# A change to a kernel

A Trainium2 kernel in Tile. Each change is traced through the code before it is run; then its result is given, and at the end why.

## The inputs

From the reference program:

~~~python
D_MODEL = 1024
BATCH = 1
SEQ = 256
DEPTH = 2
N_MIXERS = 2
N_LAYERS_A = (DEPTH + 1) // 2
N_LAYERS_B = DEPTH // 2
A_HEADS = 4
A_QK_DIM = D_MODEL // (2 * A_HEADS)
A_V_DIM = D_MODEL // A_HEADS
A_CHUNK = 128
A_HQ = A_HEADS * A_QK_DIM
A_HV = A_HEADS * A_V_DIM
A_IN_COLS = 2 * A_HQ + 2 * A_HV + 2 * A_HEADS
B_HEADS = 8
B_HEAD_DIM = D_MODEL // (2 * B_HEADS)
B_V_DIM = 2 * B_HEAD_DIM
B_ROT_DIM = B_HEAD_DIM // 4
ROPE_THETA = 500000.0
Q_BLOCK = 128
B_IN_COLS = 3 * D_MODEL
N_EXPERTS = 16
N_GROUPS = 4
EXPERTS_PER_GROUP = N_EXPERTS // N_GROUPS
TOP_K = 2
D_EXPERT = 512
MOE_BLOCK = 128
EPS = 1e-6
GRID_W = 64
CTX_LEN = 256
HEAD_DIM = 64
A_Q_HEADS = 6
A_KV_HEADS = 2
B_HEADS_2 = 6
C_GROUPS = 4
C_WIDTH = C_GROUPS * HEAD_DIM
A_Q_W = A_Q_HEADS * HEAD_DIM
A_KV_W = A_KV_HEADS * HEAD_DIM
B_W = B_HEADS_2 * HEAD_DIM
Q_W = A_Q_W + B_W
KV_W = 2 * A_KV_W + 2 * B_W
MIX_W = A_Q_W + B_W + C_WIDTH
PROJ_W = Q_W + KV_W + 3 * C_WIDTH
WIN_R = 8
WIN_C = 16
CONV_W = 3
def setup_inputs(seed=0):
    out = dict(first_inputs(seed))
    for name, value in second_inputs(seed + 1).items():
        if name != "x":
            out[name + "_2"] = value
    return out
def setup_inputs(seed=0):
    import zlib
    import numpy as np
    out = dict(_drawn_inputs(seed))
    spreads = {}
    factors = {'a_h_norm': 3.263,
     'b_q_norm': 8.0,
     'b_k_norm': 8.0,
     'b_lam_k1': 2.794,
     'b_lam_k2': 3.74,
     'b_o_norm': 3.922,
     'b_ada_2': 2.9,
     'qk_g_2': 8.0,
     'rpb_2': 31.209}
    for name, (base, spread) in spreads.items():
        noise = np.random.default_rng([zlib.crc32(name.encode()), seed]).standard_normal(out[name].shape)
        drawn = base * np.exp(spread * noise) if base else spread * noise
        out[name] = __import__('jax').numpy.asarray(drawn.astype(out[name].dtype))
    for name, factor in factors.items():
        out[name] = (out[name] * factor).astype(out[name].dtype)
    return out
~~~

## The kernel

This version passes the check below. Parts that the changes do not touch are left out, as marked.

~~~python
import math
from contextlib import ExitStack, contextmanager
from itertools import chain, islice
import numpy as np
import concourse.bass as bass
import concourse.tile as tile
from concourse import mybir
F32 = mybir.dt.float32
F32R = mybir.dt.float32r
I32 = mybir.dt.int32
AF = mybir.ActivationFunctionType
ALU = mybir.AluOpType
AX = mybir.AxisListType
PSUM = bass.MemoryType.PSUM
D = 1024
KT = 8
S = 256
EPS = 1e-6
NEG = -1e30
NF = 22
GROUPS = (8, 7, 7)
ADA_FIRST = 2
NRAW = 2
PIECE = 512
# ... lines 25 to 39 stand in the diff
        self.parts, self.at, self.n = [], {}, 0
    def add(self, name, a):
        a = np.asarray(a)
        a = a.reshape(a.shape[0], -1)
        self.at[name] = (self.n, self.n + a.shape[1])
        self.n += a.shape[1]
        self.parts.append(a)
    def array(self):
        return np.ascontiguousarray(np.concatenate(self.parts, axis=1))
def shape_constants():
    c, c1 = Cols(), Cols()
    p = np.arange(128)
    f = np.arange(128)
    z = lambda m, big: np.where(m, 0.0, big).astype(np.float32)
    c.add("ident", np.eye(128, dtype=np.float32))
    c.add("ones", np.ones((128, 128), np.float32))
    c1.add("le", (p[:, None] <= f[None, :]).astype(np.float32))
    c1.add("lt", (p[:, None] < f[None, :]).astype(np.float32))
    c1.add("causal_qk", z(p[:, None] >= f[None, :], NEG))
    c1.add("causal_kq", np.concatenate([z(p[:, None] <= f[None, :], NEG), np.zeros((128, 128), np.float32)], 1))
    c.add("swap16", (p[:, None] == (f[None, :] ^ 16)).astype(np.float32))
    d = f % 64
    c1.add("swap8", ((p[:, None] == (f[None, :] ^ 8)) & (d[None, :] < 16)).astype(np.float32))
    c.add("half", np.stack([p < 64, p >= 64], 1).astype(np.float32))
    pos = np.arange(S, dtype=np.int32)
    freq = (np.float32(1.0) / (np.float32(10000.0) ** (np.arange(16, dtype=np.float32) / np.float32(16)))).astype(np.float32)
    ang = np.stack([(pos // 64).astype(np.float32)[:, None] * freq,
                    (pos % 64).astype(np.float32)[:, None] * freq], axis=1)
    cs, sn = np.cos(ang).astype(np.float32), np.sin(ang).astype(np.float32)
    dd = p % 64
    ax, hf, fr = dd // 32, (dd // 16) % 2, dd % 16
    c.add("cos2", cs[:, ax, fr].T)
    c.add("sin2", (sn[:, ax, fr] * np.where(hf == 0, -1.0, 1.0)[None, :]).T.astype(np.float32))
    inv = (np.float32(500000.0) ** (-np.arange(0, 16, 2, dtype=np.float32) / np.float32(16))).astype(np.float32)
    c1.add("inv_freq", np.where(dd < 16, inv[dd % 8], 0.0).astype(np.float32)[:, None])
    c1.add("rope_sign", np.where(dd < 8, -1.0, 1.0).astype(np.float32)[:, None])
    c1.add("slot_row", np.broadcast_to(np.arange(352, dtype=np.float32), (128, 352)))
    tie = np.arange(15, -1, -1, dtype=np.float32)
    tie[list(FIRST)] += 1e5 * np.arange(len(FIRST), 0, -1, dtype=np.float32)
    c1.add("tie16", np.broadcast_to(tie, (128, 16)))
    c1.add("sum4", (p[:, None] % 32 == np.arange(2)[None, :]).astype(np.float32))
    c1.add("point5", np.full((128, 1), 0.5, np.float32))
    c1.add("caps", np.broadcast_to(np.array(CAPS, np.float32), (128, 16)))
    c1.add("prio4", np.broadcast_to(np.array([4, 3, 2, 1], np.float32), (128, 4)))
    col = np.arange(64)
    lo = np.clip(col - 8, 0, 48)
    win = (col[None, :] >= lo[:, None]) & (col[None, :] < lo[:, None] + 16)
    c.add("window_up", z(np.tile(win, (2, 4)), -NEG))
    return c, c1
def ktiles(w):
    k, n = w.shape
    return w.reshape(k // 128, 128, n)
def still_tiles(w):
    *lead, k, n = w.shape
# ... lines 94 to 106 left out
def lay_out(inp):
    g = {k: np.asarray(v) for k, v in inp.items()}
    A = {}
    A["xT"] = np.ascontiguousarray(g["x"][0].reshape(S, KT, 128).transpose(2, 1, 0))
# ... lines 111 to 113 left out
    for l in range(2):
        v.add(f"norm1_{l}", vec_cols(g["norm1"][l]))
        v.add(f"norm2_{l}", vec_cols(g["norm2"][l]))
        v.add(f"b_ada_{l}", vec_cols(g["b_ada"][l]))
        v.add(f"b_ada2_{l}", vec_cols(g["b_ada_2"][l]))
        for i in range(6):
            v.add(f"g_{l}_{i}", vec_cols(g["norm_g_2"][l, i]))
        for i in range(2):
            v.add(f"qk_{l}_{i}", vec_cols(np.tile(g["qk_g_2"][l, i], 2)))
        for i in range(3):
            v.add(f"conv_{l}_{i}", vec_cols(g["conv_w_2"][l, i]))
# ... lines 125 to 135 left out
    A["rows"] = r.array()
# ... lines 137 to 174 left out
class Kernel:
    def __init__(self, ctx, tc, A, vat, rat, cat, cat1):
        self.ctx, self.tc, self.nc, self.A = ctx, tc, tc.nc, A
        nc = self.nc
        self.cp = ctx.enter_context(tc.tile_pool(name="cp", bufs=1))
# ... lines 180 to 182 left out
        self.xT = self.cp.tile([128, KT, 2 * S], F32, name="xT")
# ... lines 184 to 189 left out
    def load_first(self, pool):
        nc, A = self.nc, self.A
        self.rows = pool.tile([128, self.nr], F32, name="rows")
        self.consts1 = pool.tile([128, self.ncst1], F32, name="consts1")
        nc.sync.dma_start(self.vecs, A["vecs"])
        nc.sync.dma_start(self.xT[:, :, :S], A["xT"])
    def load_second(self, pool):
# ... lines 197 to 199 left out
        r = A["rows"]
        nc.sync.dma_start(self.rows, bass.AP(tensor=r.tensor, offset=r.offset, ap=[[0, 128], [1, self.nr]]))
        self.wr = pool.tile([128, KT, 16], F32, name="wr")
        nc.sync.dma_start(self.wr, A["w_router"])
    def v(self, name):
        a, b = self.vat[name]
        return self.vecs[:, a:b]
    def r(self, name):
        a, b = self.rat[name]
        return self.rows[:, a:b]
# ... lines 210 to 217 left out
    def tp(self, shape=(128, 512)):
        return self.ps.tile(list(shape), F32, tag="tp", name="tp", bufs=self.banks[1])
    def st(self, shape=(128, 512)):
        return self.ps.tile(list(shape), F32, tag="st", name="st", bufs=self.banks[2])
    class Ring:
        def __init__(self, nc, pool, name, width, n_raw, n_parts):
            self.nc, self.pool, self.name, self.width, self.n_raw, self.n_parts = nc, pool, name, width, n_raw, n_parts
            self.spare = []
        def raw(self, src):
            a, b = src.shape[1:]
            t = self.spare.pop(0) if self.spare else self.pool.tile([128, self.width], F32, tag=self.name + "raw", name="raw", bufs=self.n_raw)
            t = t[:, :a * b]
            self.last = self.nc.sync.dma_start(t.rearrange("p (a b) -> p a b", a=a), src)
            return t
        def loads(self, src):
            a, b = src.shape[1:]
            per = max(1, self.width // b)
            for i in range(0, a, per):
                yield self.raw(src[:, i:min(a, i + per)])
        def pieces(self, src):
            a, b = src.shape[1:]
            per = max(1, self.width // b)
            for i in range(0, a, per):
                piece = src[:, i:min(a, i + per)]
                parts = [self.parts() for _ in range(0, piece.shape[1] * b, 1024)]
                yield self.raw(piece), parts
        def parts(self):
            return [self.pool.tile([128, 1024], F32R, tag=self.name + n, name=n, bufs=self.n_parts) for n in ("hi", "lo")]
    @contextmanager
    def low(self):
        p = self.tc.cur_priority
        self.tc.cur_priority = p + LOW
        yield
        self.tc.cur_priority = p
    def split(self, hi, lo, src):
        self.nc.scalar.activation(hi, src, AF.Copy)
        self.nc.vector.tensor_sub(lo, src, hi)
    def split_sum(self, hi, lo, src, col, by_pool=False):
        nc = self.nc
        if by_pool:
            nc.scalar.activation(src, src, AF.Identity, bias=col)
            nc.scalar.activation(hi, src, AF.Copy)
            nc.gpsimd.tensor_sub(lo, src, hi)
        else:
            nc.scalar.activation(hi, src, AF.Identity, bias=col)
            nc.vector.scalar_tensor_tensor(lo, src, col, hi, op0=ALU.add, op1=ALU.subtract)
    def chunks(self, ring, src, step=128):
        out = []
        for raw, parts in ring.pieces(src):
            n = raw.shape[1]
            for c, (hi, lo) in zip(range(0, n, 1024), parts):
                m = min(n, c + 1024) - c
                self.nc.scalar.activation(hi[:, :m], raw[:, c:c + m], AF.Copy)
                for i in range(0, m, PIECE):
                    e = min(m, i + PIECE)
                    self.nc.vector.tensor_sub(lo[:, i:e], raw[:, c + i:c + e], hi[:, i:e])
# ... lines 274 to 283 left out
    def ws_weights(self, ring, src):
        per = ring.width // 1024
        for m in range(0, src.shape[0], per):
            w = self.chunks(ring, src[m:m + per].rearrange("m p k -> p m k"))
            for i in range(per):
                yield w[KT * i:KT * i + KT]
    def ws_tiles(self, ring, src, u, ns):
        for m, w in enumerate(self.ws_weights(ring, src)):
            out = self.mm()
            self.ws_one(out[:, :ns[m]], w, u, slice(0, ns[m]))
            yield m, out
# ... lines 295 to 326 left out
    def xs(self, k, s):
        return self.xT[:, k, s * S:s * S + S]
# ... lines 329 to 344 left out
    class Output:
# ... lines 346 to 350 left out
        def add(self, d, s):
            kern, nc = self.kern, self.kern.nc
            y = self.y(d, s)
            if d == 0:
                t = self.acc[s] = self.pool.tile([128, 3, S], F32, tag=f"acc{s}", name="acc", bufs=1)
            else:
                t = self.pool.tile([128, 3, S], F32, tag="pt", name="ysq", bufs=2)
            nc.scalar.activation(t[:, 0], y, AF.Square)
            nc.scalar.activation(t[:, 1], y, AF.Square, scale=self.gate(d, s))
            nc.vector.scalar_tensor_tensor(t[:, 2], y, self.gate(d, s), kern.xs(d, s), op0=ALU.mult, op1=ALU.mult)
            if 0 < d < KT - 1:
                (nc.vector if d == KT - 2 else nc.gpsimd).tensor_add(self.acc[s], self.acc[s], t)
            self.late.append(lambda: self.end(d, s, t))
# ... lines 364 to 379 left out
        def y(self, d, s):
            j = self.streams.index(s)
            return self.yT[:, d, j * S:j * S + S]
        def gate(self, d, s):
# ... lines 384 to 386 left out
        def rows(self, s):
# ... lines 388 to 400 left out
    def update(self, pool, u, s, out, gs, sh):
        nc = self.nc
        rb1, rb2 = out.rows(s)
        def add(k):
            if k < KT:
                t = pool.tile([128, S], F32, tag="xs", name="xs", bufs=self.xs_bufs)
                nc.vector.scalar_tensor_tensor(t, out.y(k, s), out.gate(k, s), rb1, op0=ALU.mult, op1=ALU.mult)
                (nc.gpsimd if k else nc.vector).tensor_add(self.xs(k, s), self.xs(k, s), t)
# ... lines 409 to 421 left out
    def fill(self, n=1):
        for _, f in self.filler[:n]:
            f()
        del self.filler[:n]
    def fill_after(self, ring, n):
        with self.tc.issue_after(ring.last.ins):
# ... lines 428 to 431 left out
    def cond(self, pool, i):
# ... lines 433 to 435 left out
        nc.sync.dma_start(t, bass.AP(tensor=c.tensor, offset=c.offset + i * D, ap=[[0, 128], [1, D]]))
        nc.scalar.activation(t, t, AF.Silu)
        return t
    def ada(self, pool, l, conds, w, bias, mod, per, by_pool, ring=None):
        nc = self.nc
        ns = len(conds)
        def piece(t0):
            t = t0
            for raw in (ring or self.fill_ring or self.ring).loads(w[t:t + per].rearrange("t p k -> p t k")):
                for b in range(raw.shape[1] // D):
                    rows = raw[:, b * D:b * D + D]
                    for s, c in enumerate(conds):
                        out = rows
                        if s < ns - 1:
                            out = pool.tile([128, D], F32, tag="pt", name="junk", bufs=2)
                        if by_pool(t):
                            nc.gpsimd.tensor_mul(out, rows, c)
                            nc.scalar.activation(out, out, AF.Copy, accum_out=mod[:, t, s:s + 1])
                        else:
                            nc.vector.scalar_tensor_tensor(out, rows, 1.0, c, op0=ALU.mult, op1=ALU.mult,
                                                           accum_out=mod[:, t, s:s + 1])
                    t += 1
            if t % 8 == 0:
                r = slice(t - 8, t)
                nc.gpsimd.tensor_add(mod[:, r], mod[:, r], bias[:, r, None].to_broadcast([128, 8, ns]))
        return [((l, t // 8), lambda t=t: piece(t)) for t in range(0, w.shape[0], per)]
    def ada2(self, pool, conds, l, ring, by_pool):
        return self.ada(pool, l, conds, self.A["w_ada2"][l], self.v(f"b_ada2_{l}"), self.mod2[l], 1, by_pool, ring)
    def ada_first(self, pool):
# ... lines 465 to 468 left out
        ring = self.Ring(nc, pool, "l", 1024, NRAW, 0)
        todo = list(range(8 * ADA_FIRST))
        raws = (ring.raw(self.A["w_ada2_first"][t:t + 1].rearrange("t p k -> p t k")) for t in tuple(todo))
        ahead = [next(raws) for _ in range(NRAW)]
        def some(st, c, n=2):
            now = todo[:n]
            del todo[:n]
            if now:
                n = len(now)
                ps = self.tp()
                for i in range(n):
                    w = ahead.pop(0)
                    ahead.extend(islice(raws, 1))
# ... lines 482 to 485 left out
                rows = pool.tile([128, 2, 128], F32, tag="grow", name="grow", bufs=1)[:, :n]
                nc.any.tensor_copy(rows.rearrange("p i m -> p (i m)"), ps[:, :n * 128])
                for i in range(n):
                    nc.tensor.matmul(st[:, c + 2 * i:c + 2 * i + 2], rows[:, i], self.k("sum4"), start=True, stop=True)
                t = slice(now[0], now[0] + n)
# ... lines 491 to 493 left out
    def ffn(self, ring, pool, l, i, us, out, home):
        nc, A = self.nc, self.A
        n = len(out.streams)
        yT = out.yT = pool.tile([128, KT, n * S], F32, tag="yT", name="yT", bufs=1)
        T = n * S
        whole, parts = [slice(0, T)], [slice(j * S, j * S + S) for j in range(n)]
        by_stream = us if len(us) == n else [(c, us[0][1][..., c]) for c in parts]
        f0 = 0
        for grp, nf in enumerate(GROUPS):
            last = f0 + nf == NF
            act = home[0].tile([128, nf, 2, T], F32R, tag=home[1], name="act", bufs=1)
            for fs in ([0, 1], *([f] for f in range(2, nf))) if grp == 0 else [[f] for f in range(nf)]:
                w = {f: self.chunks(ring, A["ffn_wi"][l, i, f0 + f].rearrange("p g k n -> p g (k n)")) for f in fs}
# ... lines 507 to 517 left out
                if not last and f0 + fs[0] >= 4 and fs[0] < nf - 2:
                    self.fill_after(ring, 2)
            for d0, nd in ((0, 2), (2, 2), (4, 4)) if last and n > 1 else ((0, 2), (2, 2), (4, 2), (6, 2)):
                if not last:
                    self.fill_after(ring, 3)
                w = []
                for d in range(d0, d0 + nd, 2):
                    w += self.chunks(ring, A["ffn_wo"][l, i][:, d:d + 2, f0:f0 + nf].rearrange("p d f n -> p d (f n)"))
                for c in (parts if nd == 4 else whole):
                    for d in range(d0, d0 + nd):
# ... lines 528 to 532 left out
                        y = yT[:, d, c]
# ... lines 534 to 568 left out
    def attend(self, pool, units):
        nc = self.nc
        def scores(q, k, nk, v, vcols, out, bias):
            ps = []
            for t in range(2):
                for h in range(2):
                    half = slice(64 * h, 64 * h + 64)
                    sc = self.mm()
                    nc.tensor.matmul(sc[:, :nk], q[half, t * 128:t * 128 + 128], k[half, :nk],
                                     start=True, stop=(bias is None))
                    if bias is not None:
                        nc.tensor.matmul(sc[:, :S], self.ident, bias[:, t, h], start=False, stop=True)
                    ps.append(self.softmax(pool, sc, nk))
            return ps
        def values(ps, q, k, nk, v, vcols, out, bias):
            n = nk // 128
            pts = [pool.tile([128, 4, S], F32, tag="pt", name="pt", bufs=2) for _ in range(2)]
# ... lines 586 to 606 left out
    def mix(self, ring, pool, l, u, out, u_home, proj_home):
        nc, A = self.nc, self.A
        T = 2 * S
        TQ = S * len(out.streams)
        ns = [T] + [TQ] * 5 + [TQ] * 3 + [T] * 3
        proj = proj_home[0].tile([128, sum(ns) + 4 * 512], F32, tag=proj_home[1], name="proj", bufs=1)
        at = [sum(ns[:m]) for m in range(13)]
# ... lines 614 to 616 left out
        bias = pool.tile([128, 2, 6, S], F32, tag="yT", name="bias", bufs=1)
# ... lines 618 to 626 left out
        weights = self.ws_weights(ring, A["w2_k"][l])
        w = [next(weights) for _ in range(4)]
        for c in (slice(0, S), slice(S, T)):
# ... lines 630 to 637 left out
        acc = [self.mm() for _ in range(4)]
        for c in range(0, KT, 4):
            w = self.chunks(ring, A["w2_v"][l, c:c + 4].rearrange("k p n -> p k n"), 512)
            for k in range(c, c + 4):
                hi, lo = w[k - c]
                for j in range(4):
                    js = slice(j * 128, j * 128 + 128)
# ... lines 645 to 652 left out
        for i in range(2):
            taps = [self.v(f"conv_{l}_{t}")[:, i:i + 1] for t in range(3)]
            x, z = (pool.tile([128, 2 * S], F32, tag="xn", name=n, bufs=2)[:, :TQ] for n in ("cx", "cz"))
            y = cv[i]
            ps = [self.mm()[:, :TQ] for _ in range(3)]
            for p in ps:
                self.ws_one(p, next(weights), u, slice(0, TQ))
                self.fill_after(ring, 1)
# ... lines 661 to 663 left out
            for s in range(0, TQ, S):
                a, b = slice(s, s + S - 1), slice(s + 1, s + S)
# ... lines 666 to 668 left out
        for m in range(6):
            n = TQ if m < 3 else T
            ps = self.mm()[:, :n]
            self.ws_one(ps, next(weights), u, slice(0, n))
            self.fill_after(ring, 1)
# ... lines 674 to 676 left out
        for s in range(TQ // S):
            c0 = slice(s * S, s * S + S)
            ks = slice(0, T) if s == 0 else slice(S, T)
# ... lines 680 to 688 left out
        out.yT = pool.tile([128, KT, TQ], F32, tag="yT", name="yT", bufs=1)
        weights = self.ws_weights(ring, A["w2_o"][l])
        parts = [slice(j * S, j * S + S) for j in range(TQ // S)]
        for d0, nd in ((0, 2), (2, 2), (4, 4)):
            w = [next(weights) for _ in range(nd)]
            for c in (parts if nd == 4 else [slice(0, TQ)]):
                for d in range(d0, d0 + nd):
# ... lines 696 to 698 left out
                    nc.any.tensor_copy(out.yT[:, d, c], py)
                    for s in out.streams[c.start // S:c.stop // S]:
                        out.add(d, s)
    def gate_cols(self, pool, mod, i, g, wres):
        nc = self.nc
        t = pool.tile([128, KT, 2], F32, tag="gate", name="gate", bufs=2)
        nc.vector.tensor_scalar(t, mod[:, (i + 2) * 8:(i + 3) * 8], wres, None, op0=ALU.mult)
        nc.vector.tensor_mul(t, t, g[:, :, None].to_broadcast([128, KT, 2]))
        return t
    def second_block(self, pool, result):
        nc, A = self.nc, self.A
        conds = self.conds2
        self.ring = ring = self.Ring(nc, pool, "w", 1024, 5, 4)
        low = self.Ring(nc, pool, "l", 1024, 2, 0)
# ... lines 713 to 720 left out
        lat = right.enter_context(self.tc.tile_pool(name="lat", bufs=1, side="right", reuse_waits="tile"))
        big = dict(act=pool)
        def enter(n, s, out):
# ... lines 724 to 726 left out
            mod = self.mod2[l]
            if n not in us:
                if n == 1:
                    right.close()
                    self.early.close()
                    big["u"] = self.ctx.enter_context(self.tc.tile_pool(name="u", bufs=1, side="right", reuse_waits="tile"))
                self.need(l, i + 1)
                gs = self.scale_cols(pool, mod[:, (i + 1) * 8:(i + 2) * 8], self.v(f"g_{l}_{gi}"), 2, "gs")
# ... lines 735 to 738 left out
            gs, u, _ = us[n]
            self.update(pool, u[s], s, out, gs[:, :, s], mod[:, i * 8:(i + 1) * 8, s])
        u0 = self.start(pool, lat, 0)
        for n, (l, i, gi) in enumerate(subs):
            def gate(l=l, i=i, gi=gi):
                self.need(l, i + 2)
                return self.gate_cols(pool, self.mod2[l], i, self.v(f"g_{l}_{gi + 1}"), 1.0 if i == 3 else 0.5)
            last = self.Output(self, pool, streams[n], gate, x2, lambda o, s, n=n: enter(n + 1, s, o))
            a, b = tags[place[n]], tags[1 - place[n]]
            inputs = [(slice(0, S * len(streams[n])), us[n][2])] if n else [(slice(S, 2 * S), self.u_ctx), (slice(0, S), u0)]
            if i == 3:
                self.mix(ring, pool, l, us[n][2], last, (big[a], a), (big[b], b))
            else:
                self.ffn(ring, pool, l, i // 6, inputs, last, (big[b], b))
            last.go_on()
    def start(self, pool, home, s):
        x2 = self.x2[s] = self.cp.tile([128, 2], F32, name=f"x2_{s}")
        self.nc.vector.tensor_copy(x2, self.x_squares(pool, s))
        mod = self.mod2[0][:, :, s:s + 1]
        gs = self.scale_cols(pool, mod[:, 8:16], self.v("g_0_0"), 1, "gs0")
        u = home.tile([128, KT, 2, S], F32R, tag="u0", name="u0", bufs=1)
        self.pre(pool, u, s, self.row(self.rstd(pool, x2, 2, D, "n")), gs[:, :, 0], mod[:, 0:8, 0])
        return u
    def finish(self, pool, last, out):
        nc = self.nc
        rb, _ = last.rows(0)
        for k in range(KT):
            t = pool.tile([128, S], F32, tag="xs", name="xs", bufs=self.xs_bufs)
            nc.vector.scalar_tensor_tensor(t, last.y(k, 0), last.gate(k, 0), rb, op0=ALU.mult, op1=ALU.mult)
            nc.vector.tensor_add(self.xs(k, 0), self.xs(k, 0), t)
        for t in range(2):
            for h in range(2):
                tp = self.tp()
                for k in range(4):
                    nc.tensor.transpose(tp[:, k * 128:k * 128 + 128],
                                        self.xT[:, 4 * h + k, t * 128:t * 128 + 128], self.ident)
# ... lines 775 to 779 left out
    def pre1(self, pool, mod, g):
        gs = self.scale_cols(pool, mod[:, 8:16], g, 1, "gs")
        u = pool.tile([128, KT, 2, S], F32R, tag="u", name="u", bufs=1)
        self.pre(pool, u, 0, self.x_rows(pool), gs[:, :, 0], mod[:, 0:8, 0])
        return u
    def pre_moe(self, pool, mod, g):
        nc = self.nc
        gs = self.scale_cols(self.pool1, mod[:, 32:40], g, 1, "gs")
        rb = self.x_rows(self.pool1)
        u = [pool.tile([128, 4, S], F32, tag="xg", name="um", bufs=2) for _ in range(2)]
        for k in range(KT):
            t = u[k // 4][:, k % 4]
            nc.vector.scalar_tensor_tensor(t, self.xs(k, 0), gs[:, k], rb[:, :S], op0=ALU.mult, op1=ALU.mult)
            nc.scalar.activation(t, t, AF.Identity, bias=mod[:, 24 + k])
# ... lines 794 to 797 left out
        tp = self.tp()[:, :2 * n]
# ... lines 799 to 801 left out
    def tokens_by_cols(self, u, src):
        nc = self.nc
        acc = [[self.mm() for _ in range(2)] for _ in range(S // 128)]
        for k2 in range(0, KT, 2):
            w = self.chunks(self.ring, src[k2:k2 + 2].rearrange("k p n -> p k n"), 512)
            self.fill()
            for k in range(k2, k2 + 2):
                for j in range(S // 128):
                    js = slice(j * 128, j * 128 + 128)
# ... lines 811 to 816 left out
    def project_out(self, w, o, gate):
        nc = self.nc
        weights = self.ws_weights(self.ring, w)
        for d0, nd in ((0, EARLY), *((d, 1) for d in range(EARLY, KT))):
            tiles = [(next(weights), self.mm()[:, :S]) for _ in range(nd)]
# ... lines 822 to 825 left out
            for d, (_, py) in enumerate(tiles, d0):
                nc.vector.scalar_tensor_tensor(self.xT[:, d, :S], py, gate[:, d, :], self.xT[:, d, :S],
# ... lines 828 to 830 left out
    def mlstm(self, pool, u, gate):
# ... lines 832 to 843 left out
        tp = self.to_tokens(pool, st[:16, :S], 16).rearrange("p (j i c) -> p j i c", j=2, i=2)
# ... lines 845 to 900 left out
        for m, ps in self.ws_tiles(self.ring, A["a_qk"], u, [S] * 8):
# ... lines 902 to 908 left out
        for h in range(H):
            for j, dt, ts in ((0, dt0, slice(0, S)), (1, dt1, slice(128, S))):
# ... lines 911 to 927 left out
        for h in range(H):
# ... lines 929 to 933 left out
            for i in range(2):
                c = slice(h * 256 + i * 128, h * 256 + i * 128 + 128)
# ... lines 936 to 945 left out
        for m, ps in self.ws_tiles(self.ring, A["a_o"], u, [S] * 8):
# ... lines 947 to 961 left out
        self.project_out(A["a_out"], o, gate)
    def rope_tables(self, pool):
# ... lines 964 to 967 left out
        nc.sync.dma_start(pos, bass.AP(tensor=p.tensor, offset=p.offset, ap=[[0, 128], [1, S]]))
# ... lines 969 to 985 left out
        for _ in range(1):
# ... lines 987 to 1005 left out
    def diff_attention(self, pool, u, gate, o):
# ... lines 1007 to 1019 left out
        weights = self.ws_weights(self.ring, A["b_qk"])
# ... lines 1021 to 1025 left out
        def project(h, i, st):
            if h < H:
                out = self.mm()[:, :S]
                self.ws_one(out, next(weights), u, slice(0, S))
# ... lines 1030 to 1036 left out
        def scores(h):
            out = ps[h] = []
            for t in range(2):
# ... lines 1040 to 1044 left out
                for c in range(2):
                    half = slice(64 * c, 64 * c + 64)
# ... lines 1047 to 1051 left out
                    scs.append(sc)
# ... lines 1053 to 1061 left out
                out.append(pp)
        def values(h, st):
# ... lines 1064 to 1071 left out
            c = slice(h * 128, h * 128 + 128)
# ... lines 1073 to 1082 left out
        for h in range(-2, H):
# ... lines 1084 to 1094 left out
            c = slice(0 if h + 2 < H else 8, 10 if h >= 0 else 8)
# ... lines 1096 to 1100 left out
        self.project_out(A["b_out"], o, gate)
    def route(self, pool, u):
# ... lines 1103 to 1139 left out
        gf = gsel.rearrange("p j g -> p (j g)")
        nc.vector.tensor_mul(sel, sel, gf[:, :, None].to_broadcast([128, G, 4]))
        self_s = sel.rearrange("p (j g) i -> p j (g i)", j=2)
        gate = t_([128, 2, 16], "gate")
        nc.vector.tensor_mul(gate, sc, self_s)
        gsum = t_([128, 2], "gsum")
        nc.vector.tensor_reduce(gsum, gate, axis=AX.X, op=ALU.add)
        nc.vector.reciprocal(gsum, gsum)
        nc.vector.tensor_mul(gate, gate, gsum[:, :, None].to_broadcast([128, 2, 16]))
        st = self.st()
        nc.tensor.matmul(st[:, 0:16], self.k("lt"), self_s[:, 0], start=True, stop=True)
        nc.tensor.matmul(st[:, 16:32], self.k("lt"), self_s[:, 1], start=True, stop=False)
        nc.tensor.matmul(st[:, 16:32], self.ones, self_s[:, 0], start=False, stop=True)
        nc.tensor.matmul(st[:, 32:48], self.ones, self_s[:, 0], start=True, stop=False)
        nc.tensor.matmul(st[:, 32:48], self.ones, self_s[:, 1], start=False, stop=True)
        slot = t_([128, 2, 16], "slot")
        nc.vector.tensor_scalar(slot, st[:, :32].rearrange("p (j e) -> p j e", j=2), 1.0, None, op0=ALU.add)
        nc.vector.tensor_mul(slot, slot, self_s)
        nc.vector.tensor_scalar(slot, slot, -1.0, None, op0=ALU.add)
        return gate, slot, st[:, 32:48]
    def sort(self, pool, gate, slot, counts):
        nc = self.nc
        t_ = lambda shape, name: pool.tile(shape, F32, tag="rt_" + name, name="rt_" + name, bufs=1)
        cnt = t_([128, 16], "cnt")
        key = t_([128, 16], "key")
        nc.vector.tensor_copy(cnt, counts)
        nc.vector.scalar_tensor_tensor(key, cnt, 16.0, self.k("tie16"), op0=ALU.mult, op1=ALU.add)
        B3 = [128, 16, 16]
        big = t_(B3, "big")
        hot = t_(B3, "hot")
        rank = t_([128, 16], "rank")
        nc.vector.tensor_tensor(big, key[:, None, :].to_broadcast(B3), key[:, :, None].to_broadcast(B3), op=ALU.is_gt)
        nc.vector.tensor_reduce(rank, big, axis=AX.X, op=ALU.add)
        idx = self.k("slot_row")[:, :16]
        nc.vector.tensor_tensor(hot, rank[:, None, :].to_broadcast(B3), idx[:, :, None].to_broadcast(B3),
                                op=ALU.is_equal)
        def in_order(out, vals):
            nc.vector.tensor_mul(big, hot, vals[:, None, :].to_broadcast(B3))
            nc.vector.tensor_reduce(out, big, axis=AX.X, op=ALU.add)
        order = t_([128, 16], "order")
        in_order(order, idx)
        ids = pool.tile([1, 16], I32, tag="rt_ids", name="rt_ids", bufs=1)
        nc.vector.tensor_copy(ids, order[:1])
        scnt = t_([128, 16], "scnt")
        in_order(scnt, cnt)
        nc.vector.tensor_sub(scnt, scnt, self.k("caps"))
        most = t_([128, 1], "most")
        nc.vector.tensor_reduce(most, scnt, axis=AX.X, op=ALU.max)
        over = pool.tile([1, 1], I32, tag="rt_over", name="rt_over", bufs=1)
        nc.vector.tensor_scalar(over, most[:1], 0.0, None, op0=ALU.max)
        sslot = t_([128, 2, 16], "sslot")
        sgate = t_([128, 2, 16], "sgate")
        for j in range(2):
# ... lines 1193 to 1203 stand in the diff
        G = pool.tile([128, 2, 128], F32, tag="G", name="G", bufs=2)
        PT = pool.tile([128, S], F32, tag="PT", name="PT", bufs=2)
        for r, base, c, m in parts:
            row = self.k("slot_row")[:, base:base + m]
            for j in range(2):
                nc.vector.tensor_scalar(P[:, j, c:c + m], row, slot[:, j, r:r + 1], None, op0=ALU.is_equal)
                nc.vector.tensor_scalar(G[:, j, c:c + m], row, slot[:, j, r:r + 1], gate[:, j, r:r + 1],
                                        op0=ALU.is_equal, op1=ALU.mult)
        tp = self.tp()
        for j in range(2):
            nc.tensor.transpose(tp[:, j * 128:j * 128 + 128], G[:, j], self.ident)
        nc.any.tensor_copy(PT, tp[:, :S])
        xg = pool.tile([128, KT, 128], F32, tag="xg", name="xg", bufs=2)
        for h in range(2):
            tp = self.tp()
            for kk in range(4):
                k = 4 * h + kk
                for j in range(2):
                    nc.tensor.matmul(tp[:, kk * 128:kk * 128 + 128], ht[:, j, k * 128:k * 128 + 128], P[:, j],
# ... lines 1223 to 1229 stand in the diff
                for t in range(c, c + m, 32):
                    nc.tensor.matmul(ps[t:t + 32], x[:, t:t + 32], w[i][:, s], start=first, stop=last)
        pg = [self.mm(), self.mm()]
        for k in range(KT):
            if k % 2 == 0:
                w = next(weights)
            for half in range(2):
                o = (k % 2) * 1024 + half * 512
                tiles(xg[:, k], w, pg[half], slice(o, o + 512), k == 0, k == KT - 1)
        t = self.pool1.tile([128, 2 * S], F32, tag="xn", name="xn", bufs=2)
        marks = [nc.scalar.activation(t, pg[0], AF.Silu), nc.vector.tensor_mul(t, t, pg[1])]
        tp = self.tp()
        for f in range(4):
            last = nc.tensor.transpose(tp[:, f * 128:f * 128 + 128], t[:, f * 128:f * 128 + 128], self.ident)
        at = pool.tile([128, 4, 128], F32, tag="at", name="at", bufs=2)
        nc.any.tensor_copy(at.rearrange("p f s -> p (f s)"), tp)
        py = [self.mm(), self.mm()]
        for f in range(4):
            if f % 2 == 0:
                w = next(weights)
            for half in range(2):
                o = (f % 2) * 1024 + half * 512
                tiles(at[:, f], w, py[half], slice(o, o + 512), f == 0, f == 3)
        yb = pool.tile([128, D], F32, tag="yb", name="yb", bufs=1)
        for half in range(2):
            nc.any.tensor_copy(yb[:, half * 512:half * 512 + 512], py[half])
        for d2 in range(KT // 2):
            tp = self.tp()
# ... lines 1258 to 1276 stand in the diff
        hy = self.pool1.tile([128, 2 * KT * S], F32, tag="u", name="hy", bufs=1)
        ht = hy[:, :KT * S].rearrange("p (j d) -> p j d", j=2)
        yT = hy[:, KT * S:].rearrange("p (d s) -> p d s", d=KT)
        for h in range(2):
            for j in range(2):
                tp = self.tp()
                for k in range(4):
                    nc.tensor.transpose(tp[:, k * 128:k * 128 + 128], u[h][:, k, j * 128:j * 128 + 128], self.ident)
                nc.any.tensor_copy(ht[:, j, h * 512:h * 512 + 512], tp)
        first = self.gather(pool, [(e, 0, c, m) for e, (_, c, m) in zip(FIRST, QUADS[0])], ht, gate, slot)
        gate, slot, ids, over = self.sort(pool, gate, slot, cnt)
# ... lines 1288 to 1311 stand in the diff
        self.load_first(pool)
# ... lines 1313 to 1322 stand in the diff
                    self.fill(8)
                    self.load_second(pool)
                    with self.low():
                        nc.sync.dma_start(self.xT[:, :, S:], A["ctxT"])
                        self.conds2 = [self.cond(self.cp, i) for i in (1, 2)]
                o = p.tile([128, KT, 2, S], F32R, tag="o", name="o", bufs=1) if l else None
                if l:
                    self.ada_first(p)
                u = self.pre1(pool, mod, self.v(f"norm1_{l}"))
                if l == 0:
                    self.mlstm(p, u, mod[:, 16:24])
                    self.fill(len(self.filler))
                    self.filler = ada[1]
                else:
                    self.diff_attention(p, u, mod[:, 16:24], o)
            if l == 1:
                self.early = self.ctx.enter_context(ExitStack())
                early = self.early.enter_context(self.tc.tile_pool(name="early", bufs=1, side="right", reuse_waits="tile"))
            with self.tc.tile_pool(name=f"moe{l}", bufs=1, reuse_waits="tile") as p, \
                    self.tc.tile_pool(name=f"moew{l}", bufs=1, side="right", reuse_waits="tile") as pw:
                self.ring = self.Ring(nc, pw, "w", 2048, SLOTS[l], 0)
                if l and SPARE:
# ... lines 1345 to 1351 stand in the diff
    with ExitStack() as ctx:
        kern = Kernel(ctx, tc, A, *cols)
        with tc.tile_pool(name="b1", bufs=1) as pool, tc.tile_pool(name="ps1", bufs=1, space=PSUM) as kern.ps:
            kern.banks, kern.xs_bufs = (4, 2, 2), 4
            kern.first_block(pool)
        if first_only:
            nc.sync.dma_start(out, kern.xT[:, :, :S])
            return
        with tc.tile_pool(name="b2", bufs=1, reuse_waits="tile") as pool, tc.tile_pool(name="ps2", bufs=1, reuse_waits="tile", space=PSUM) as kern.ps:
            kern.banks, kern.xs_bufs = (5, 2, 1), 5
            kern.second_block(pool, out)
def kernel(**inputs):
    import concourse.bacc as bacc
    from concourse.bass_utils import run_bass_kernel_spmd
    A, *cols = lay_out(inputs)
    nc = bacc.Bacc("TRN2", target_bir_lowering=False, num_devices=1)
    arrays = {f"in_{n}_dram": a for n, a in A.items()}
    aps = {n: nc.dram_tensor(f"in_{n}_dram", a.shape, mybir.dt.from_np(a.dtype), kind="ExternalInput").ap()
           for n, a in A.items()}
    out = nc.dram_tensor("out_0_dram", (S, D), F32, kind="ExternalOutput").ap()
    with tile.TileContext(nc) as tc:
        build(tc, aps, out, cols)
    r = run_bass_kernel_spmd(nc, [arrays], core_ids=[0])
    return r.results[0]["out_0_dram"].reshape(1, S, D)
~~~

## The check

Each version is built for the chip and then run in the instruction-level simulator with its race detector on. The run must end, and the outputs must be finite and agree with the reference within bounds. A version can fail by a data race, a semaphore race, a deadlock, NaN or inf, wrong values, a read of memory that it has not written, or a refusal by the build. The simulator fills memory that was never written with NaN and refuses most reads of bytes that still belong to an earlier tile. Tile gives a tile its slot at its first write; tiles of one tag take their slots in the order in which the code first writes them, while other ready work may be reordered; a deadlock over slots is found when the kernel is built. The race detector takes semaphore waits and drains, with what follows from them, as order. Queue order serves between TensorE's matmuls and transposes, except in the row-tile case below; on another engine it does not order a compute instruction's write after an earlier compute instruction's read, whatever the distance. It also counts as data races, when nothing orders them, two engines on one PSUM bank and 32-partition quadrant, reads included; two matmuls from different row tiles of one tiling mode into one bank and quadrant; and two Pool instructions in which different Q7 cores both read or both write the same 16 partitions, the cores being counted from each operand's start partition. A wait on an engine's compute instruction covers its earlier compute instructions. Most reads of SBUF or PSUM bytes last written under another tensor's name are refused, padding included.

## Change 1, to the kernel above

~~~diff
--- before.py
+++ after.py
@@ -25,15 +25,15 @@
 LOW = 10 ** 6
 AHEAD = 1
 PIECES = 6
-SLOTS = 12, 12
+SLOTS = 11, 11
 SPARE = 2
 EARLY = 3
 LAM_INIT = 0.8 - 0.6 * math.exp(-0.3)
 TWO_PI = 2.0 * math.pi
 FIRST = 0, 8, 4
-QUADS = (((0, 0, 64), (1, 64, 64)), ((2, 0, 64), (4, 64, 64)), ((3, 0, 96), (11, 96, 32)), ((5, 0, 64), (6, 64, 64)),
-         ((7, 0, 64), (8, 64, 64)), ((9, 0, 64), (12, 64, 32), (13, 96, 32)),
-         ((10, 0, 64), (14, 64, 32), (15, 96, 32)))
+QUADS = (((0, 0, 64), (1, 64, 64)), ((2, 0, 64), (4, 64, 64)), ((3, 0, 96), (11, 96, 32)),
+         ((9, 0, 64), (12, 64, 32), (13, 96, 32)), ((10, 0, 64), (14, 64, 32), (15, 96, 32)),
+         ((5, 0, 64), (6, 64, 64)), ((7, 0, 64), (8, 64, 64)))
 CAPS = [dict((r, m) for q in QUADS for r, _, m in q)[r] for r in range(16)]
 class Cols:
     def __init__(self):
@@ -1193,11 +1193,11 @@
             in_order(sslot[:, j], slot[:, j])
             in_order(sgate[:, j], gate[:, j])
         return sgate, sslot, ids, over
-    def expert_weights(self, l, e):
+    def expert_weights(self, ring, l, e):
         for w in ("moe_gu", "moe_down"):
             src = self.A[w][l].rearrange("e c p k n -> e c p (k n)")
             for i in range(src.shape[1]):
-                yield self.ring.raw(src[e, i].rearrange("e p n -> p e n"))
+                yield ring.raw(src[e, i].rearrange("e p n -> p e n"))
     def gather(self, pool, parts, ht, gate, slot):
         nc = self.nc
         P = pool.tile([128, 2, 128], F32, tag="P", name="P", bufs=2)
@@ -1223,7 +1223,7 @@
                                      start=(j == 0), stop=(j == 1))
             nc.any.tensor_copy(xg[:, 4 * h:4 * h + 4].rearrange("p k s -> p (k s)"), tp)
         return xg, PT
-    def experts(self, pool, parts, weights, xg, PT, yT):
+    def experts(self, pool, parts, weights, xg, PT, add):
         nc = self.nc
         def tiles(x, w, ps, s, first, last):
             for i, (c, m) in enumerate(parts):
@@ -1258,19 +1258,19 @@
             for d in (2 * d2, 2 * d2 + 1):
                 nc.tensor.matmul(tp[:, (d % 2) * S:(d % 2) * S + S], yb[:, d * 128:d * 128 + 128], PT,
                                  start=True, stop=True)
-            yv = yT[:, 2 * d2:2 * d2 + 2].rearrange("p d s -> p (d s)")
-            nc.vector.tensor_add(yv, yv, tp)
+            add(d2, tp)
         return marks + [last]
-    def moe(self, pool, l, mod, g, gate_col, fills, early):
+    def moe(self, pool, l, mod, g, gate_col, over_ring, fills, early):
         nc = self.nc
         spare = len(self.ring.spare)
-        weights = [self.expert_weights(l, slice(e, e + 1)) for e in FIRST]
+        weights = [self.expert_weights(self.ring, l, slice(e, e + 1)) for e in FIRST]
         ahead = [[], [], []]
         for i in range(PIECES):
             self.fill(fills[i])
             for e in range(2):
-                ahead[e].append(next(weights[e]))
-        ahead[2] += islice(weights[2], self.ring.n_raw + spare - 2 * PIECES)
+                if sum(map(len, ahead)) < self.ring.n_raw + spare:
+                    ahead[e].append(next(weights[e]))
+        ahead[2] += islice(weights[2], max(0, self.ring.n_raw + spare - 2 * PIECES))
         weights = [chain(a, w) for a, w in zip(ahead, weights)]
         u = self.pre_moe(pool, mod, g)
         gate, slot, cnt = self.route(pool, u)
@@ -1288,24 +1288,34 @@
         regs = [nc.values_load(ids[:, r:r + 1], engines=[mybir.EngineType.SP], min_val=0, max_val=15)
                 for r in range(16)]
         nc.gpsimd.memset(yT, 0.0)
+        def to_y(d2, y):
+            yv = yT[:, 2 * d2:2 * d2 + 2].rearrange("p d s -> p (d s)")
+            nc.vector.tensor_add(yv, yv, y)
+        def to_x(d, y):
+            nc.vector.scalar_tensor_tensor(self.xT[:, d, :S], y, gate_col[:, d, :], self.xT[:, d, :S],
+                                           op0=ALU.mult, op1=ALU.add)
         for quad in QUADS:
             rows = first if quad is QUADS[0] else self.gather(pool, [(r, 0, c, m) for r, c, m in quad], ht, gate, slot)
-            given = [weights[r] if r < len(FIRST) else self.expert_weights(l, bass.ds(regs[r], 1)) for r, _, _ in quad]
-            marks = self.experts(pool, [c for _, *c in quad], zip(*given), *rows, yT)
+            given = zip(*[weights[r] if r < len(FIRST) else self.expert_weights(self.ring, l, bass.ds(regs[r], 1))
+                          for r, _, _ in quad])
+            add = to_y
+            if quad is QUADS[-1]:
+                given = chain([next(given) for _ in range(self.ring.n_raw // len(quad))], given)
+                reg = nc.values_load(over)
+                with self.tc.If(reg > 0):
+                    for r in range(16):
+                        for base in range(CAPS[r], S, 128):
+                            self.experts(pool, [(0, 128)], zip(self.expert_weights(over_ring, l, bass.ds(regs[r], 1))),
+                                         *self.gather(pool, [(r, base, 0, 128)], ht, gate, slot), to_y)
+                for d in range(KT):
+                    to_x(d, yT[:, d])
+                add = lambda d2, y: [to_x(2 * d2 + i, y[:, i * S:i * S + S]) for i in range(2)]
+            marks = self.experts(pool, [c for _, *c in quad], given, *rows, add)
             if early and quad is QUADS[2]:
                 with ExitStack() as after:
                     for m in marks:
                         after.enter_context(self.tc.issue_after(m.ins))
                     self.u_ctx = self.start(self.pool1, early, 1)
-        reg = nc.values_load(over)
-        with self.tc.If(reg > 0):
-            for r in range(16):
-                for base in range(CAPS[r], S, 128):
-                    self.experts(pool, [(0, 128)], zip(self.expert_weights(l, bass.ds(regs[r], 1))),
-                                 *self.gather(pool, [(r, base, 0, 128)], ht, gate, slot), yT)
-        for d in range(KT):
-            nc.vector.scalar_tensor_tensor(self.xT[:, d, :S], yT[:, d], gate_col[:, d, :], self.xT[:, d, :S],
-                                           op0=ALU.mult, op1=ALU.add)
     def first_block(self, pool):
         nc, A = self.nc, self.A
         self.pool1 = pool
@@ -1313,10 +1323,10 @@
         conds = [self.cond(pool, 0)]
         self.mod1 = [pool.tile([128, 48, 1], F32, name=f"mod1_{l}") for l in range(2)]
         ada = [self.ada(pool, l, conds, A["w_ada"][l], self.v(f"b_ada_{l}"), self.mod1[l], 2,
-                        lambda t, l=l: True if l else (t >= 16 and t % 2 == 0)) for l in range(2)]
+                        lambda t, l=l: t >= 16 or t % 2 == 0 if l else (t >= 16 and t % 2 == 0)) for l in range(2)]
         for l in range(2):
             mod = self.mod1[l]
-            with self.tc.tile_pool(name=f"mix{l}", bufs=1) as p:
+            with self.tc.tile_pool(name=f"mix{l}", bufs=1, reuse_waits="tile") as p:
                 self.ring = self.Ring(nc, p, "w", 1024, 6, 4)
                 if l == 0:
                     self.filler = ada[0]
@@ -1345,7 +1355,7 @@
                     spare = early.tile([128, SPARE, 2048], F32, tag="u0", name="spare", bufs=1)
                     self.ring.spare = [spare[:, i] for i in range(SPARE)]
                 self.fill_ring = self.Ring(nc, p, "f", 2048, 2, 0)
-                self.moe(p, l, mod, self.v(f"norm2_{l}"), mod[:, 40:48], (0,) * 6 if l else (2, 1, 1, 2, 2, 0), early if l else None)
+                self.moe(p, l, mod, self.v(f"norm2_{l}"), mod[:, 40:48], self.Ring(nc, pw, "over", 2048, 1, 0), (0,) * 6 if l else (2, 1, 1, 2, 2, 0), early if l else None)
                 self.fill_ring = None
 def build(tc, A, out, cols, first_only=False):
     nc = tc.nc
~~~

### Trace

1. Hunks in order.
- `SLOTS` 12 → 11: tag "wraw" of pool `pw`, slots of [128, 2048] fp32, 8 KiB per partition.
- `QUADS` reordered: the last quad is now `((7, 0, 64), (8, 64, 64))`; `CAPS` is built per rank.
- `expert_weights` takes a `ring` argument.
- `experts` takes a callback `add` in place of `yT`.
- The DVE add into `yT` becomes `add(d2, tp)`; `moe` takes `over_ring`; the prefetch into `ahead` is capped by `n_raw + spare`.
- The `If` block and the `yT` → `xT` update move inside the last quad, after a prefetch of its weights; the last quad adds straight from PSUM `tp` into `xT`.
- `by_pool` of the first-block `ada` changes for l = 1; pool `mix{l}` gets `reuse_waits="tile"`.
- New ring "over" in `pw`: tag "overraw", width 2048, one slot.

2. `QUADS`. Each rank keeps its size (9: 64, 12 and 13: 32, 10: 64, 14 and 15: 32, 5 to 8: 64), so `CAPS` is unchanged. `QUADS[0]` and `QUADS[2]` keep their places, and rank 2, the last that uses `weights[r]`, is still in quad 1. Only the order of the sums into `yT` moves.

3. Space in `pw`. Before 12 × 8 KiB = 96 KiB; now 11 × 8 + 8 = 96 KiB. No growth.

4. Pieces per expert. `experts` calls `next(weights)` for k = 0, 2, 4, 6 and for f = 0, 2: 4 + 2 = 6, equal to `PIECES = 6`. Each piece is read at `o` up to 1024 + 512 + 512 = 2048, one slot.

5. Prefetch cap, l = 0: `n_raw + spare` = 11. Write order e0p0, e1p0, e0p1, …, e1p4, e0p5 makes 11; e1p5 is skipped; `max(0, 11 - 12)` gives 0 for expert 2. Can e1p5 get a slot? It is drawn by `zip` at f = 2 of quad 0, after the matmuls of piece 0 are traced; those need only e0p0, e1p0 and `xg`, none of which needs a twelfth slot. The slot of e0p0 is released and e1p5 loads. For l = 1, spare = 2 and the cap is 13: 12 pieces, of which the first two go to `spare`, ten to slots, plus one piece of expert 2 takes slot eleven. Quad 1 then holds that piece while the remaining ten slots rotate, and each `zip` tuple needs at most 3 at once. The l = 0 fills go through `fill_ring`, tag "fraw", not this ring.

6. Prefetch in the last quad: `range(self.ring.n_raw // len(quad))` = 11 // 2 = 5 tuples, 10 tiles of 11 slots. They are written before the `If` and read only after it. All earlier quads' readers of "wraw" are traced before this point, so ten slots come free without the `If`. The sixth tuple is drawn after the `If`: one tile takes slot eleven, the other the slot released by the k = 0, 1 matmuls. Inside the `If`, weights come from `over_ring`, so the held slots block nothing.

7. One slot in "overraw": piece 0 is loaded, read by `tiles` for k = 0, 1, released; piece 1 is drawn at k = 2. `zip` of one generator fetches nothing ahead. After piece 3 the down pieces follow the same way. Load and use alternate; no two pieces are needed together.

8. The last quad's `rows` are gathered before the `If`: `rows = ... self.gather(...)` comes first, giving `xg` (tag "xg", `bufs=2`) and `PT` (tag "PT", `bufs=2`), read only after the `If`. Does the `If` body starve? Each body trip does `gather` then `experts`: its `PT` is last read by the final matmuls of its own `experts`, its `xg` by its own first `tiles`. With one slot held, the body runs on the other: trip n + 1 writes `PT` after trip n's last matmul, and `xg` after trip n's k loop. Trip n never depends on trip n + 1's tiles except through PSUM "tp" (2 banks). Trip n + 1's `tp` for the `G` transposes is first written after trip n's `tp` tiles, by tag order, so it cannot take a bank that trip n still needs; holding one while `PT` is pending leaves trip n its already allotted banks. No cycle forms. `P` and `G` of the last gather are fully read inside `gather`. The `um` tiles that share tag "xg" are last read by the transposes into `ht` and by `route`, before quad 1.

9. Does the body overwrite the held `xg` or `PT`? They stay live until the final `experts`, so their slots are not handed out. Before the change no pool tile of these tags was held unread across the `If`, but `ht`, `yT`, `gate` and `slot` were live across it. How the builder treats a tag with one slot held outside and one rotating inside the block, the Trainium skill does not say; the count of step 8 leaves one slot free, which suffices.

10. Values. Old: x += gate · (sum of all quads + overflow). New: `yT` is memset to 0, takes quads 0 to 5 and the overflow through `to_y`, then `to_x(d, yT[:, d])` for d = 0 to 7; then the last quad adds `y[:, i * S:i * S + S]` for d = 2·d2 + i. For d2 = 0: d = 0, 1 from columns 0:256 and 256:512, matching the matmul target `tp[:, (d % 2) * S:...]`; d2 = 3 gives d = 6, 7. The sum is linear, so only rounding differs. `ht` was formed before and lies in `hy`, so the early update of `xT[:, :, :S]` changes no expert input. `start(..., 1)` works on stream 1, columns S onward.

11. New operand: `scalar_tensor_tensor` on DVE with `y` in PSUM, `xT` in SBUF, pointer scalar `gate_col[:, d, :]` of shape [128, 1]. The Trainium skill, "PSUM — Partial Sum Buffer", allows VectorE at most one tensor input from PSUM; there is one. Both halves of `tp` are written by `start=True` matmuls before `add`; the second clears bits, not data. Both reads are on DVE, so no second engine reads the bank, and Tile tracks the matmul write against the read. Repeated updates of `xT[:, d, :S]` are tracked tile accesses.

12. `by_pool`: for l = 1 it parses as `t >= 16 or t % 2 == 0`; odd t below 16 now take the DVE branch, which writes `mod[:, t, s:s + 1]` through `accum_out` with the same product. With one condition, `out = rows` in both branches. For l = 0 nothing changes.

13. `reuse_waits="tile"` on `mix{l}`: its definition is not printed. No tile of `p` is seen read after the pool closes; the bodies of `mlstm` and `diff_attention` are mostly left out.

14. Weighing. No printed line gives a certain fault. Possible, in order: a slot deadlock or refusal at build from tiles held across the `If`, then a race from the new reuse mode. The riskiest new access is the held `xg`/`PT` and ten "wraw" tiles across the `If`; it is closed by `bufs=2` on both tags and by `self.expert_weights(over_ring, ...)`. The forecast is a pass.

Verdict before the run: it passes the check (chance of passing: 70 in 100).

### Result

The version deadlocked.

~~~text
DeadlockException: Deadlock detected!
Tile PT_3238 (needed by I-3235, BassTileConditionalBlock from kernel.py::1305) is waiting for a slot of tag 'PT' (without tag= or offset=, a tile's tag is its name) of pool 'moe0' (bufs=2); only 1 of that tag's slots is held (by PT_3174), but this control-flow block can't start until as many are free as its body uses.
If the tiles on a line above must be live at the same time, raise bufs= for their tag or give some of them another tag.
  line 1382, in kernel: with tile.TileContext(nc) as tc:
~~~

## Trying a fix

The message says that the conditional block of line 1305, `with self.tc.If(reg > 0):`, needs `PT_3238` of tag "PT" in pool 'moe0' (`bufs=2`). One slot is held by `PT_3174`, and the block starts only when as many are free as its body uses. The body gathers on many trips and so uses both. The last quad's `rows = first if ... else self.gather(...)` stands before the block, while `experts` reads that `PT` after it: the holder waits for the block and the block for the holder. The change set this off by moving the block inside the last quad, between those lines. `xg` is held alike under tag "xg". A repair must leave both tags free across the block. Gathering after it does so for both without more space and keeps the weight prefetch.

~~~diff
--- before.py
+++ after.py
@@ -1296,5 +1296,4 @@
                                            op0=ALU.mult, op1=ALU.add)
         for quad in QUADS:
-            rows = first if quad is QUADS[0] else self.gather(pool, [(r, 0, c, m) for r, c, m in quad], ht, gate, slot)
             given = zip(*[weights[r] if r < len(FIRST) else self.expert_weights(self.ring, l, bass.ds(regs[r], 1))
                           for r, _, _ in quad])
@@ -1311,4 +1310,5 @@
                     to_x(d, yT[:, d])
                 add = lambda d2, y: [to_x(2 * d2 + i, y[:, i * S:i * S + S]) for i in range(2)]
+            rows = first if quad is QUADS[0] else self.gather(pool, [(r, 0, c, m) for r, c, m in quad], ht, gate, slot)
             marks = self.experts(pool, [c for _, *c in quad], given, *rows, add)
             if early and quad is QUADS[2]:
~~~

For earlier quads nothing is traced between the old and new places, since `given` is lazy. In the last quad only weights stay held across the block: ten "wraw" tiles, a tag the body never uses, because it loads through "overraw". Its "PT", "xg", "P" and "G" slots all come free first. No space is added. What could still hide is a fault from `reuse_waits="tile"` on `mix{l}` or from the one-slot ring; neither shows in printed lines. Chance of passing: 85 in 100.

The patched version passed the check.

The run confirms that moving the gather below the block lets the build finish and the check pass; the patched version was not run on a chip. It cures the fault for the check. It gives up gathering the last quad before the block. The "xg" half was not tested alone. The forecast's "only weights stay held" is too narrow: `ht`, `yT`, `gate` and `slot` are live across the block too. "A repair must leave both tags free" is too strict: the message also offers more `bufs=` or another tag for some of the tiles (neither was run).

## Why change 1 failed

The deciding rule comes from the message: the block "can't start until as many are free as its body uses". `range(CAPS[r], S, 128)` gives two trips per rank, 32 in all, each with its own `PT`, so the body rotates through both slots. Before the change the `If` stood after the loop, when the last reader of every quad's `PT` and `xg` had already been traced.

On a chip. The build stops while the instructions are being ordered, so no program exists and nothing reaches a chip.

The trace in hindsight. Step 8 visited the place and closed it wrongly: "With one slot held, the body runs on the other". It assumed that slots are given out tile by tile inside the block as in straight-line code. Step 9 left open how the builder treats such a tag, yet closed with "leaves one slot free, which suffices", and step 14 took `bufs=2` as the closing line.

A `tc.If` block is scheduled as one unit, and the instructions inside it cannot be interleaved with those outside. The printed code showed a separate "over" ring that keeps the body off the held "wraw" slots, while `PT` and `xg` got no such separation. `xg` was held the same way and would likely have been reported next (not run); the patched version frees it too. Step 14's other risk, `reuse_waits="tile"`, remains in the patched version and did not fail the check. The counts of steps 3 to 6 hold.

To carry over. When a `tc.If` block is moved between a tile's write and its last read, list every tag that the body allocates and check that as many slots as the body uses are free at entry. A tag with `bufs=2` that the body rotates through cannot have one slot held from outside by a tile that the body does not use.
